# A change to a kernel

A Trainium2 kernel in raw Bass. Each change is traced through the code before it is run; then its result is given, and at the end why.

## The inputs

From the reference program:

~~~python
D_MODEL = 1024
BATCH = 1
SEQ = 2048
DEPTH = 1
D_MIX = D_MODEL
HG_HEADS = 4
HG_DK = 128
HG_DV = 128
HG_WIDTH = HG_HEADS * HG_DV
HG_CHUNK = 64
AT_HEADS = 8
AT_HEAD_DIM = 64
AT_WIDTH = AT_HEADS * AT_HEAD_DIM
DILATED_PATTERNS = ((128, 1), (512, 4), (2048, 16))
ATT_BLOCK = 128
ROPE_THETA = 10000.0
NORM_EPS = 1e-6
IN_SPLITS = (HG_HEADS * HG_DK, HG_HEADS * HG_DK, HG_WIDTH, HG_WIDTH,
             AT_WIDTH, AT_WIDTH, AT_WIDTH, AT_WIDTH)
IN_COLS = sum(IN_SPLITS)
kernel_name = "hgrn2_dilated_attn_parallel_hybrid"
_drawn_inputs = setup_inputs
def setup_inputs(seed: int = 0) -> dict:
    key = jax.random.key(seed)
    ks = jax.random.split(key, 8)
    x = jax.random.normal(ks[0], (BATCH, SEQ, D_MODEL), jnp.float32)
    norm_w = 1.0 + 0.02 * jax.random.normal(ks[1], (DEPTH, D_MODEL), jnp.float32)
    w_in = jax.random.normal(ks[2], (DEPTH, D_MODEL, IN_COLS), jnp.float32) * D_MODEL ** -0.5
    hgrn_lb_logits = 0.5 * jax.random.normal(ks[3], (DEPTH + 1, HG_HEADS * HG_DK), jnp.float32)
    hg_norm_w = 1.0 + 0.02 * jax.random.normal(ks[4], (DEPTH, HG_HEADS * HG_DV), jnp.float32)
    w_out = jax.random.normal(ks[5], (DEPTH, D_MIX, D_MODEL), jnp.float32) * D_MIX ** -0.5
    final_norm_w = 1.0 + 0.02 * jax.random.normal(ks[6], (D_MODEL,), jnp.float32)
    return {"x": x, "norm_w": norm_w, "w_in": w_in, "hgrn_lb_logits": hgrn_lb_logits,
            "hg_norm_w": hg_norm_w, "w_out": w_out, "final_norm_w": final_norm_w}
def setup_inputs(seed=0):
    import zlib
    import numpy as np
    out = dict(_drawn_inputs(seed))
    spreads = {}
    factors = {'norm_w': 4.613, 'hgrn_lb_logits': 2.71, 'hg_norm_w': 7.514, 'final_norm_w': 2.738}
    for name, (base, spread) in spreads.items():
        noise = np.random.default_rng([zlib.crc32(name.encode()), seed]).standard_normal(out[name].shape)
        drawn = base * np.exp(spread * noise) if base else spread * noise
        out[name] = __import__('jax').numpy.asarray(drawn.astype(out[name].dtype))
    for name, factor in factors.items():
        out[name] = (out[name] * factor).astype(out[name].dtype)
    return out
~~~

## The kernel

This version passes the check below. Parts that the changes do not touch are left out, as marked.

~~~python
import itertools
from contextlib import ExitStack
import numpy as np
import concourse.bass as bass
from concourse import mybir
F32 = mybir.dt.float32
F32R = mybir.dt.float32r
I32 = mybir.dt.int32
ALU = mybir.AluOpType
ACT = mybir.ActivationFunctionType
P = 128
SEQ, D = 2048, 1024
KT_N = D // P
TILES = SEQ // P
HG_UNITS, AT_UNITS = 4, 4
DENSE = HG_UNITS
AT_BLOCKS = AT_UNITS * 4
AT_TILES = AT_UNITS * 16
HG_PIECES = 4 * (2 * HG_UNITS + 3)
# ... lines 20 to 25 stand in the diff
AT_SLOTS = 3
MX_SLOTS = 4
BLOCKS = 4
BT = SEQ // BLOCKS
CH = BT // P
HD = 64
EPS = 1e-6
# ... lines 33 to 37 left out
HG_BLOCKS = HG_UNITS * BLOCKS
HG_TILES = ((3, 3, 3, 3), (4, 4, 4, 4), (4, 4, 4, 4), (2, 3, 6, 5))
SPLIT_AT = (1, 4, 7, 10)
# ... lines 41 to 74 left out
def filler_parts():
# ... lines 76 to 80 left out
    return [(kind, n, part) for kind, n in groups for part in range(PARTS)]
def filler_bank(kind, n):
    if n == 0 and kind != "Z":
        return 0 if kind == "A" else 7
    index = 3 * n + {"A": -1, "B": 0, "Z": 4}[kind]
    return 7 if index % 2 else 0
# ... lines 87 to 90 left out
def far_runs(tile):
    runs, kk, many = [], 0, tile // CH % BLOCKS + 1
    while kk < many:
        run = min(many - kk, FAR_SLOTS - far_slot(tile, kk) % FAR_SLOTS)
        runs.append((kk, run))
        kk += run
# ... lines 97 to 103 stand in the diff
    at_dram = nc.dram_tensor("attended", (D // 2, SEQ), F32, kind="Internal").ap()
    wt_dram = nc.dram_tensor("mix_weights", (AT_BLOCKS, 2, 2, BT), F32, kind="Internal").ap()
    stat_dram = nc.dram_tensor("far_stats", (AT_BLOCKS, BT * 4), F32, kind="Internal").ap()
    with ExitStack() as ctx:
        BASE = 1152
        def at(name, start, shape, dt=F32):
            return nc.alloc_sbuf_tensor_at(name, [P] + list(shape), dt, offset=BASE + 4 * start)
        def sem(name):
            return ctx.enter_context(nc.semaphore(name))
        bank = [ctx.enter_context(nc.psum_tensor(f"bank{i}", [P, 512], F32)) for i in range(8)]
        U_HI, U_LO, W_AT, STAGE, IDENT, SG, VG, ROOM_AT, NW = 0, 16384, 32768, 40960, 41984, 42112, 42368, 42880, 57040
        ROOM = NW - ROOM_AT
        u_hi = at("u_hi", U_HI, [KT_N, SEQ], F32R)
        u_lo = at("u_lo", U_LO, [KT_N, SEQ], F32R)
        w_hi = [at(f"w_hi{s}", W_AT + 4096 * s, [KT_N, GC], F32R) for s in range(2)]
        w_lo = [at(f"w_lo{s}", W_AT + 4096 * s + 2048, [KT_N, GC], F32R) for s in range(2)]
        w_raw = at("w_raw", W_AT + 4096 + 2048, [KT_N, GC])
        stage = [at(f"stage{s}", STAGE + 512 * s, [2, GC]) for s in range(2)]
        ident = at("ident", IDENT, [P])
        vg_tile = [at(f"vg_tile{s}", VG + GC * s, [GC]) for s in range(2)]
        sg_tile = [at(f"sg_tile{s}", SG + P * s, [P]) for s in range(2)]
        nw = at("nw", NW, [KT_N])
# ... lines 126 to 129 left out
            def take(self, *shape):
                n = int(np.prod(shape))
                a = room[:, self.at:self.at + n]
                self.at += n
                assert self.at <= ROOM, self.at
                if len(shape) == 2:
                    a = a.rearrange("p (a b) -> p a b", a=shape[0])
                elif len(shape) == 3:
                    a = a.rearrange("p (a b c) -> p a b c", a=shape[0], b=shape[1])
                return a
        r = Room()
        tri = r.take(3 * P).bitcast(I32).rearrange("p (m t) -> p m t", m=3)
        lb_all, omlb_all = r.take(HG_UNITS), r.take(HG_UNITS)
        lb, omlb = r.take(1), r.take(1)
        lb_in, lb_tmp = r.take(2, HG_UNITS), r.take(HG_UNITS)
        half_neg = r.take(16)
        g_all = r.take(HG_UNITS + 1, P)
        g_cur = r.take(P)
        qb, kb, fb, Ab, Rb, Vb = (r.take(BT) for _ in range(6))
        sgq, osq = r.take(BT), r.take(BT)
        base_k, base_q, lev8, lev16, lev32, lev64 = (r.take(BT) for _ in range(6))
# ... lines 151 to 153 left out
        states = [r.take(CH, P) for _ in range(2)]
        tot = {h: r.take(BT // h) for h in (8, 16, 32, 64, 128)}
        vg_blk = [r.take(CH, GC) for _ in range(2)]
        ms_o, rs_o = r.take(CH), r.take(CH)
        p = Room()
        p.at = r.at - 2 * CH * GC - 2 * CH
# ... lines 160 to 170 stand in the diff
        p_near = at("p_near", W_AT + 2048 + 1536, [2, 2 * P])
        near_m = at("near_m", SG, [2 * P])
        o_nf = at("o_nf", VG, [2, BT])
        spot = [VG + 2 * BT]
        def take(name, shape, dt=F32):
            where = spot[0]
            spot[0] += int(np.prod(shape))
            assert spot[0] <= NW, spot[0]
            return at(name, where, shape, dt), where
# ... lines 180 to 182 left out
        r1, _ = take("r1", [BT])
        t2, t2_at = take("t2", [BT])
        t3, _ = take("t3", [BT])
        turned = [at("turned0", t1_at, [2, BT], F32R), at("turned1", t2_at, [2, BT], F32R)]
        tab, tab_at = take("tab", [2, BT])
        wide = at("wide", tab_at, [2, BT])
        far_v, _ = take("far_v", [FAR_SLOTS, P])
        near_v, _ = take("near_v", [NEAR_SLOTS, P])
        p_far, _ = take("p_far", [2, BT])
        far_m, _ = take("far_m", [BT])
        gate, _ = take("gate", [BT])
# ... lines 194 to 197 left out
        w16, _ = take("w16", [2, 2, CH])
# ... lines 199 to 202 left out
        strips = iter([U + SEQ * k + D + 512 * z for U in (U_HI, U_LO) for k in range(KT_N) for z in range(2)])
        def late(name, shape, dt=F32):
            where = [next(strips) for _ in range(int(np.prod(shape)) // 512)]
            assert where[-1] - where[0] < D
            return at(name, where[0], shape, dt)
        mT_hi = [late(f"mT_hi{s}", [KT_N, P], F32R) for s in range(2)]
        mT_lo = [late(f"mT_lo{s}", [KT_N, P], F32R) for s in range(2)]
        xr = [late(f"xr{s}", [D]) for s in range(MX_SLOTS)]
        hh = [late(f"hh{s}", [D]) for s in range(2)]
        hsq, fw = late("hsq", [D]), late("fw", [D])
        at_in = [late(f"at_in{s}", [4, P]) for s in range(AT_SLOTS)]
        mx = [late(f"mx{s}", [D // 2]) for s in range(MX_SLOTS)]
        last_gate = late("last_gate", [BT])
        ms_f, rs_f, o_half = at("ms_f", STAGE, [TILES]), at("rs_f", STAGE + TILES, [TILES]), at("o_half", STAGE + 2 * TILES, [1])
        def gate_of(n):
            return last_gate[:, :] if n == AT_BLOCKS - 1 else gate[:, :]
        def level_bank(l):
            return bank[2] if l < 2 else bank[3]
        def level_cols(l, i):
            first = (0, 256, 0, 256, 384)[l] + 64 * i
            return slice(first, first + 64)
        def y_bank(t, half):
            return ((bank[0], bank[7]) if t == 0 or t % 2 else (bank[3], bank[6]))[half]
        def turn_bank(t):
            return (bank[0], bank[7])[t] if t < 2 else bank[1 + t % 2]
# ... lines 228 to 234 stand in the diff
        gate_done, gated, vg_stored0 = sem("gate_done"), sem("gated"), sem("vg_stored0")
        vg_stored1, q_ready, f_ready = sem("vg_stored1"), sem("q_ready"), sem("f_ready")
        sq_done, f_read, q_read = sem("sq_done"), sem("f_read"), sem("q_read")
        fk_ready, lev_ready, lev_mm = sem("fk_ready"), sem("lev_ready"), sem("lev_mm")
        lev_read, kt_mm, kt_read = sem("lev_read"), sem("kt_mm"), sem("kt_read")
# ... lines 240 to 245 left out
        rs_half, dve_step, pool_step = sem("rs_half"), sem("dve_step"), sem("pool_step")
# ... lines 247 to 271 left out
        x_landed = [x_landed0, x_landed1, sem("x_landed2"), sem("x_landed3")]
# ... lines 273 to 311 left out
        def unit_pieces(v):
            first = HG_PIECES + 2 + 6 * (v - 1)
# ... lines 314 to 317 left out
        def _(sp):
            def after(semaphore, value):
                sp.wait_ge(semaphore, value)
                if not isinstance(value, int):
                    sp.sem_inc(passed_sp, 1)
            def load_piece(n, i):
                if not (isinstance(n, int) and 4 * n + i < 2):
                    after(lo_done, n * 4 + (i - 1))
                sp.dma_start(stage[i % 2][:, :, :],
                             w_groups[bass.ds(n, 1), :, 2 * i:2 * i + 2, :].rearrange("a p k c -> (a p) k c"))\
                    .then_inc(w_landed[i % 2], 16)
            def phase1_store(U, t, values=False):
                if values:
                    after(sig_done, U * 16 + (t + 1))
                    sp.dma_start(v_dram[U - HG_UNITS, t * P:(t + 1) * P, :], vg_tile[t % 2][:, :]).then_inc(vg_stored[t % 2], 16)
                    return
                after(gated, U * 16 + (t + 1))
                sp.dma_start(vg_dram[bass.ds(U, 1), t * P:(t + 1) * P, :].rearrange("a t c -> (a t) c"),
                             vg_tile[t % 2][:, :]).then_inc(vg_stored[t % 2], 16)
            for counted in (q_read, f_read, kt_read, st_ready, out_done0, out_done1, lev_ready, kt_mm,
                            u_mm, osq_done, rs_done, fk_ready, o_mm, out_stored0, out_stored1):
                sp.sem_inc(counted, ONE)
# ... lines 340 to 364 stand in the diff
                after(out_stored[b % 2], u * 32 + (16 * (b // 2) + ONE))
                sp.dma_start(vg_blk[b % 2], vg_dram[u, b * BT:(b + 1) * BT, :].rearrange("(c t) n -> t c n", c=CH))\
                    .then_inc(vg_loaded[b % 2], 16)
            for kind, u, i in HG_STEPS:
                if kind == "N" and u == 0:
                    load_vg(0, 0)
                    load_vg(0, 1)
                elif kind == "G":
                    load_piece(2 * u + 2, i)
                elif kind == "H":
                    load_piece(2 * u + 3, i)
                elif kind == "Z":
                    after((out_done0, out_done1)[i % 2], u * 2 + (i // 2 + 1 + ONE))
                    dst = mixed_dram[i * BT:(i + 1) * BT, u * P:(u + 1) * P]
                    sp.dma_start(dst.rearrange("(c t) n -> t c n", c=CH), vg_blk[i % 2][:, :, P:GC])\
# ... lines 380 to 388 left out
            def load_mixed(t):
                sp.dma_start(mx[t % MX_SLOTS][:, :], mixed_dram[t * P:(t + 1) * P, :]).then_inc(mx_landed[t % MX_SLOTS], 16)
            def load_residual(t):
                sp.dma_start(xr[t % MX_SLOTS][:, :], x[t * P:(t + 1) * P, :]).then_inc(xr_landed[t % MX_SLOTS], 16)
# ... lines 393 to 395 left out
            def store_output(n):
                v, b = divmod(n, BLOCKS)
                sp.dma_start(at_dram[v * P:(v + 1) * P, b * BT:(b + 1) * BT], wide[:, 0, :]).then_inc(comb_stored, 16)
            def load_table(n):
                sp.dma_start(tab[:, :, :], rope[n % BLOCKS]).then_inc(tab_landed, 16)
            def load_unit_piece(piece):
                v, rest = (0, 4 + piece - HG_PIECES) if piece < HG_PIECES + 2 else divmod(piece - HG_PIECES + 4, 6)
                after(lo_done, piece - 1)
                sp.dma_start(stage[piece % 2][:, :, :].rearrange("p a b -> p (a b)"), w_units[v, rest]).then_inc(w_landed[piece % 2], 16)
# ... lines 405 to 416 left out
            def gather_queries(n, h):
                for z in range(2):
                    src = turned[z][32 * h:32 * h + 32, :, :].bitcast(F32).rearrange("p a b -> p (a b)")
                    sp.dma_start(qd[(2 * n + h) % Q_SLOTS][64 * z:64 * z + 64, :, :].bitcast(F32).rearrange("p a b -> p (a b)"),
                                 src[:, None, :].to_broadcast([32, 2, 2 * BT])).then_inc(qd_landed[h], 16)
# ... lines 422 to 426 left out
            sp.dma_start(near_m[:, :], near_mask).then_inc(mask_landed, 16)
            sp.dma_start(far_m[:, :], far_mask).then_inc(mask_landed, 16)
# ... lines 429 to 451 left out
            def store_weights(n):
                after(wt_read, n + 1)
                sp.dma_start(wt_dram[n].rearrange("f h (c t) -> (f h c) t", c=CH), wide[0:16, 1, 0:P]).then_inc(wt_stored, 16)
# ... lines 455 to 460 left out
            for T in range(AT_TILES):
# ... lines 462 to 516 left out
                if T == AT_TILES - 2:
                    sp.dma_start(fw[:, :], final_w).then_inc(fw_landed, 16)
# ... lines 519 to 523 left out
            for t in range(AT_SLOTS, TILES):
# ... lines 525 to 527 left out
                if t >= MX_SLOTS:
# ... lines 529 to 534 left out
                    sp.dma_start(out[z * P:(z + 1) * P, :], hh[z % 2][:, :]).then_inc(fin_stored[z % 2], 16)
# ... lines 536 to 541 left out
            for t in range(TILES - MX_SLOTS, TILES):
                after(fin_done, t + 1)
                sp.dma_start(out[t * P:(t + 1) * P, :], hh[t % 2][:, :]).then_inc(fin_stored[t % 2], 16)
# ... lines 545 to 547 left out
        def _(pe):
            def split_matmuls(dst, lhs_hi, lhs_lo, rhs_hi, rhs_lo, done, pieces=None):
                for k in range(KT_N):
# ... lines 551 to 554 left out
                    last = nc.tensor.matmul(dst, lhs_lo(k), rhs_hi(k), start=False, stop=(k == KT_N - 1))
                    if k == KT_N - 1:
                        last.then_inc(done, 1)
                    yield last
            def run(matmuls):
                for _ in matmuls:
                    pass
            def phase1_tile(U, t, beside):
                if t >= 2:
                    pe.wait_ge(sig_done, U * 16 + (t - 1))
                if beside == "queries":
                    pe.wait_ge(q_read, HG_BLOCKS + ONE)
                if beside == "hgrn" and t % 2:
                    pe.wait_ge(st_ready, steps_before("M", ("T", U - 1, t)) + ONE)
                sl = slice(t * P, (t + 1) * P)
                yield from split_matmuls(vz_bank(t, beside)[:, 0:GC],
                                         lambda k: u_hi[:, k, sl], lambda k: u_lo[:, k, sl],
                                         lambda k: w_hi[0][:, k, :], lambda k: w_lo[0][:, k, :], vz_ready,
# ... lines 573 to 601 stand in the diff
                n = BLOCKS * u + b
                if n == 0:
                    pe.wait_ge(sig_done, TILES)
                sl = slice(b * BT, (b + 1) * BT)
                pe.wait_ge(q_read, u * 4 + (b + ONE))
                yield from split_matmuls(bank[0][:, :], lambda k: w_hi[1][:, k, 0:P], lambda k: w_lo[1][:, k, 0:P],
                                         lambda k: u_hi[:, k, sl], lambda k: u_lo[:, k, sl], q_ready,
                                         u * 8 + 4 if b == 0 else None)
            def forgets(u, b):
                sl = slice(b * BT, (b + 1) * BT)
                pe.wait_ge(f_read, u * 4 + (b + ONE))
                yield from split_matmuls(bank[1][:, :], lambda k: w_hi[1][:, k, P:GC], lambda k: w_lo[1][:, k, P:GC],
                                         lambda k: u_hi[:, k, sl], lambda k: u_lo[:, k, sl], f_ready)
            def scan_block(u, b, beside):
                pe.wait_ge(lev_ready, u * 4 + (b + 1 + ONE))
                pe.wait_ge(kt_read, u * 4 + (b + ONE))
                for c in range(CH):
                    last = nc.tensor.transpose(bank[4][:, c * P:(c + 1) * P], kb[:, c * P:(c + 1) * P], ident[:, :])
# ... lines 620 to 750 left out
            pe.wait_ge(q_read, HG_UNITS * 4 + ONE)
            pe.wait_ge(sig_done, HG_UNITS * 16 + 16)
# ... lines 753 to 759 left out
            def key_tiles(h, T):
                v, t = divmod(T, TILES)
                own = ks[h][:, :]
# ... lines 763 to 904 left out
        def _(act):
            def split_hi(n, i, slot):
                if not (isinstance(n, int) and n == 0):
                    act.wait_ge(w_landed[i % 2], n * 32 + 16 * (i // 2))
                elif i < 2:
                    act.wait_ge(w_landed[i], 16)
                else:
                    act.wait_ge(w_first[i - 2], 16)
                raw = first_raw(i) if isinstance(n, int) and n == 0 else stage[i % 2][:, :, :]
                nc.scalar.copy(w_hi[slot][:, 2 * i:2 * i + 2, :], raw).then_inc(hi_done, 1)
            def split_unit_hi(piece):
                hi, _, raw = dst_of(piece)
                act.wait_ge(w_landed[piece % 2], 16 * (piece // 2))
                nc.scalar.copy(hi, raw).then_inc(hi_done, 1)
            def phase1_tile(U, t, beside):
                vz = vz_bank(t, beside)
                act.wait_ge(vz_ready, U * 16 + (t + 1))
                if not (isinstance(U, int) and U == 0 and t < 2):
                    act.wait_ge(vg_stored[t % 2], U * 128 + 16 * (t // 2))
                if isinstance(U, int) and U >= HG_UNITS:
                    nc.scalar.copy(vg_tile[t % 2][:, :], vz[:, 0:GC]).then_inc(sig_done, 1)
                else:
                    nc.scalar.copy(vg_tile[t % 2][:, :], vz[:, 0:GC])
# ... lines 928 to 952 stand in the diff
                        act.wait_ge(vz_ready, u * 16 + 16)
                    split_hi(2 * u + 2, b, 0)
                elif kind == "W":
                    if b == 0:
                        act.wait_ge(f_ready, u * 4 + 4)
                    split_hi(2 * u + 3, b, 1)
# ... lines 959 to 968 left out
                elif kind == "M":
                    act.wait_ge(kt_mm, u * 4 + (b + 1 + ONE))
                    act.wait_ge(u_mm, u * 4 + (b + ONE))
                    nc.scalar.copy(k_tok.rearrange("p c k -> p (c k)"), bank[4][:, :]).then_inc(kt_read, 1)
# ... lines 973 to 982 left out
            def queries_keys_hi(n):
# ... lines 984 to 986 left out
                nc.scalar.copy(turned[1][:, 0, :], t3[:, :]).then_inc(qk_hi, 1)
# ... lines 988 to 997 left out
            def exps(T, far):
# ... lines 999 to 1001 left out
                for h in range(2):
# ... lines 1003 to 1005 left out
                    nc.scalar.activation(buf, buf, ACT.Exp, scale=-1.0, bias=stt[:, j, h:h + 1],
                                         accum_out=stt[:, j, 2 + h:3 + h]).then_inc(e_done, 1)
            def take_near(T):
                act.wait_ge(pt_mm, 3 * T + 1)
                act.wait_ge(pv_mm, T)
                if T % TILES == 0:
                    nc.scalar.copy(pT[0][:, 1, :], bank[4][:, P:2 * P])
                    nc.scalar.copy(pT[0][:, 3, :], bank[4][:, 3 * P:4 * P]).then_inc(pt_near_far1, 1)
                else:
                    nc.scalar.copy(pT[0][:, :, :].rearrange("p a b -> p (a b)"), bank[4][:, :]).then_inc(pt_near_far1, 1)
            def take_far1(T):
# ... lines 1017 to 1019 left out
                nc.scalar.copy(pT[2][:, 0:g + 1, :].rearrange("p a b -> p (a b)"), bank[4][:, 0:P * (g + 1)]).then_inc(pt_near_far1, 1)
            def take_output(T):
# ... lines 1022 to 1028 left out
                nc.scalar.copy(o_nf[:, :, j * P:(j + 1) * P], bank[6][:, half:half + 2 * P].rearrange("p (f t) -> p f t", f=2)).then_inc(o_read, 1)
# ... lines 1030 to 1033 left out
            def load_out_weights(j):
                act.wait_ge(z_ready, AT_BLOCKS - 3 + j // 4)
                rows = slice(2 * (j % 4), 2 * (j % 4) + 2)
                nc.scalar.dma_start(wo_raw[j // 4][:, rows, :], w_out[j // 4, :, rows, :]).then_inc(wo_landed[j], 16)
            def out_weights_hi(j):
                act.wait_ge(wo_landed[j], 16)
                rows = slice(2 * (j % 4), 2 * (j % 4) + 2)
                nc.scalar.copy(wo_hi[j // 4][:, rows, :], wo_raw[j // 4][:, rows, :]).then_inc(wo_hi_done, 1)
            def mixed_hi(t):
# ... lines 1043 to 1047 left out
                nc.scalar.copy(mT_hi[t % 2][:, 0:4, :].rearrange("p a b -> p (a b)"), turn_bank(t)[:, :]).then_inc(mhi_done, 1)
# ... lines 1049 to 1094 left out
            for t in range(2, TILES + 2):
# ... lines 1096 to 1102 left out
                nc.scalar.activation(hsq[:, :], hh[t % 2][:, :], ACT.Square, accum_out=ms_f[:, t - 2:t - 1]).then_inc(hsq_done, 1)
        @block.gpsimd
        def _(pool):
            def split_lo(n, i, slot):
                pool.wait_ge(hi_done, n * 4 + (i + 1))
                raw = first_raw(i) if isinstance(n, int) and n == 0 else stage[i % 2][:, :, :]
                nc.gpsimd.tensor_tensor(w_lo[slot][:, 2 * i:2 * i + 2, :], raw,
                                        w_hi[slot][:, 2 * i:2 * i + 2, :].bitcast(F32), ALU.subtract)\
                    .then_inc(lo_done, 1)
            def split_unit_lo(piece):
                hi, lo, raw = dst_of(piece)
                pool.wait_ge(hi_done, piece + 1)
                nc.gpsimd.tensor_tensor(lo, raw, hi.bitcast(F32), ALU.subtract).then_inc(lo_done, 1)
            def phase1_tile(U, t, beside):
                z = vg_tile[t % 2][:, P:GC]
                if not (isinstance(U, int) and U >= HG_UNITS):
                    pool.wait_ge(sig_done, U * 16 + (t + 1))
                    nc.gpsimd.tensor_tensor(z, z, sg_tile[t % 2][:, :], ALU.mult).then_inc(gate_done, 1)
                    pool.wait_ge(gate_done, U * 16 + (t + 1))
                    nc.gpsimd.tensor_tensor(z, z, g_cur, ALU.mult).then_inc(gated, 1)
                if beside == "prologue" and t in SPLIT_AT:
                    split_lo(1, SPLIT_AT.index(t), 1)
            nc.gpsimd.memset(ident[:, :], 0.0).then_inc(pool_step, 1)
            nc.gpsimd.memset(half_neg, -0.5).then_inc(pool_step, 1)
            pool.wait_ge(pool_step, 2)
# ... lines 1128 to 1151 stand in the diff
                    pool.wait_ge(gated, u * 16 + 16)
                    nc.gpsimd.tensor_copy(g_cur, g_all[:, u + 1, :]).then_inc(cur_ready, 1)
                    pool.wait_ge(cur_ready, u + 1)
                elif kind == "V":
                    split_lo(2 * u + 2, b, 0)
                elif kind == "W":
                    split_lo(2 * u + 3, b, 1)
                elif kind == "K":
# ... lines 1160 to 1166 left out
                    nc.gpsimd.tensor_scalar(fb, fb, omlb[:, 0:1], lb[:, 0:1], ALU.mult, ALU.add)
                    nc.gpsimd.tensor_scalar(kb, kb, omlb[:, 0:1], None, ALU.mult).then_inc(fk_ready, 1)
                elif kind == "O":
# ... lines 1170 to 1175 left out
                    nc.gpsimd.tensor_scalar(rs_o, ms_o, 1.0 / P, EPS, ALU.mult, ALU.add).then_inc(rs_half, 1)
                    pool.wait_ge(rs_half, u * 4 + (b + 1))
                    nc.gpsimd.tensor_tensor(rs_o, rs_o, half_neg[:, 0:CH], ALU.pow).then_inc(rs_done, 1)
# ... lines 1179 to 1184 left out
            def keys_first(n, pieces):
# ... lines 1186 to 1193 left out
                nc.gpsimd.tensor_tensor(r1[64:128, :].rearrange("p (c m) -> p c m", c=CH), classes(t1[64:128, :]), classes(t3[64:128, :]),
                                        ALU.subtract).then_inc(k_first, 1)
            def keys_second(n):
                pool.wait_ge(b_read, n + 1)
                pool.wait_ge(k_first, n + 1)
                nc.gpsimd.tensor_tensor(t3[64:128, :].rearrange("p (c m) -> p c m", c=CH), classes(t1[64:128, :]), classes(t2[64:128, :]),
                                        ALU.add).then_inc(k_second, 1)
                pool.wait_ge(k_second, n + 1)
            def combine(n):
                pool.wait_ge(wide_landed, 32 * (n + 1))
                pool.wait_ge(o_read, 4 * (n + 1))
                nc.gpsimd.tensor_tensor(wide[:, 0, :], wide[:, 0, :], o_nf[:, 0, :], ALU.mult).then_inc(weighed, 1)
                far = wide[:, 1, :].rearrange("p (m c) -> p m c", c=CH)
                nc.gpsimd.tensor_tensor(far, far, o_nf[:, 1, :].rearrange("p (c m) -> p m c", c=CH), ALU.mult).then_inc(weighed, 1)
                pool.wait_ge(weighed, 2 * n + 2)
                nc.gpsimd.tensor_tensor(wide[:, 0, :], wide[:, 0, :], wide[:, 1, :], ALU.add).then_inc(comb_added, 1)
                pool.wait_ge(z_done, n + 1)
                pool.wait_ge(comb_added, n + 1)
                nc.gpsimd.tensor_tensor(wide[:, 0, :], wide[:, 0, :], gate_of(n), ALU.mult).then_inc(comb_done, 1)
# ... lines 1213 to 1217 left out
            def out_weights_lo(j):
                pool.wait_ge(wo_hi_done, j + 1)
                rows = slice(2 * (j % 4), 2 * (j % 4) + 2)
                nc.gpsimd.tensor_tensor(wo_lo[j // 4][:, rows, :], wo_raw[j // 4][:, rows, :], wo_hi[j // 4][:, rows, :].bitcast(F32),
                                        ALU.subtract).then_inc(wo_lo_pool, 1)
# ... lines 1223 to 1240 left out
            nc.gpsimd.memset(o_half[:, :], -0.5).then_inc(pool_step, 1)
            own += 1
            for t in range(TILES):
                pool.wait_ge(hsq_done, t + 1)
                nc.gpsimd.tensor_scalar(ms_f[:, t:t + 1], ms_f[:, t:t + 1], 1.0 / D, EPS, ALU.mult, ALU.add).then_inc(pool_step, 1)
                own += 1
                pool.wait_ge(pool_step, own)
                nc.gpsimd.tensor_tensor(rs_f[:, t:t + 1], ms_f[:, t:t + 1], o_half[:, :], ALU.pow).then_inc(frs_done, 1)
# ... lines 1249 to 1251 left out
        def _(dve):
# ... lines 1253 to 1259 left out
            def restart():
                settle()
                dve.sem_clear(dve_step)
                count[0] = 0
            def tt(dst, a_, b_, op=ALU.mult):
# ... lines 1265 to 1302 stand in the diff
                    tick(nc.vector.reciprocal(lb_tmp, lb_tmp))
                    settle()
                    tick(tt(lb_all, lb_in[:, 0, :], lb_tmp))
                    settle()
                    tick(nc.vector.tensor_scalar(lb_all, lb_all, 1e-6, 1.0 - 1e-6, ALU.max, ALU.min))
                    settle()
                    nc.vector.tensor_scalar(omlb_all, lb_all, -1.0, 1.0, ALU.mult, ALU.add).then_inc(lb_ready, 1)
            dve.wait_ge(ulo_done, TILES)
# ... lines 1311 to 1321 left out
            def hg_part():
                for kind, u, b in HG_STEPS:
                    if kind == "N" and u > 0:
                        restart()
                    elif kind == "P":
                        dve.wait_ge(sq_done, u * 4 + (b + 1))
                        settle()
                        tt(qb, bank[0][:, :], sgq).then_inc(q_read, 1)
# ... lines 1330 to 1468 left out
            def rope_first(n):
# ... lines 1470 to 1472 left out
                tt(t3[:, :], bk, tab[:, 1, :]).then_inc(sin_done, 1)
                dve.wait_ge(sin_done, n + 1)
                tick(tt(r1[0:64, :], t1[0:64, :], t3[0:64, :], ALU.subtract))
            def rope_second(n):
# ... lines 1477 to 1479 left out
                tt(t1[:, :], bk, tab[:, 0, :]).then_inc(b_read, 1)
                dve.wait_ge(b_read, n + 1)
                tt(t3[0:64, :], t1[0:64, :], t2[0:64, :], ALU.add).then_inc(roped, 1)
            def queries_keys_lo(n):
                dve.wait_ge(qk_hi, n + 1)
                tt(turned[0][:, 1, :], r1[:, :], turned[0][:, 0, :].bitcast(F32), ALU.subtract)
                tt(turned[1][:, 1, :], t3[:, :], turned[1][:, 0, :].bitcast(F32), ALU.subtract).then_inc(qk_lo, 1)
            def lows(T, far):
# ... lines 1488 to 1490 left out
                for h in range(2):
                    first = 2 if j == 0 else 1
                    dve.wait_ge(s_ready, 3 * T + (2 + h if far else first))
# ... lines 1494 to 1500 left out
                    nc.vector.tensor_tensor_reduce(out=dst, in0=src, in1=msk, scale=1.0, scalar=3e38, op0=ALU.add, op1=ALU.min,
                                                   accum_out=stt[:, j, h:h + 1]).then_inc(s_taken, 1)
# ... lines 1503 to 1507 left out
            def differences(n):
# ... lines 1509 to 1516 left out
                tt(eb[:, :, :], top[:, :, :], far[:, :, 0:2], ALU.subtract).then_inc(diff_done, 1)
# ... lines 1518 to 1541 left out
            def mixed_lo(t):
                dve.wait_ge(mhi_done, t + 1)
                tt(mT_lo[t % 2][:, 4:8, :], at_in[t % AT_SLOTS][:, :, :], mT_hi[t % 2][:, 4:8, :].bitcast(F32), ALU.subtract)
                tt(mT_lo[t % 2][:, 0:4, :].rearrange("p a b -> p (a b)"), turn_bank(t)[:, :],
                   mT_hi[t % 2][:, 0:4, :].rearrange("p a b -> p (a b)").bitcast(F32), ALU.subtract).then_inc(mlo_done, 1)
            def residual(z, q):
# ... lines 1548 to 1552 left out
                tt(hh[z % 2][:, cols], y_bank(z, q)[:, :], xr[z % MX_SLOTS][:, cols], ALU.add).then_inc(hsum_done, 1)
# ... lines 1554 to 1559 left out
            for T in range(AT_TILES):
# ... lines 1561 to 1576 left out
                if i == (1 if n == AT_BLOCKS - 1 else 3):
                    dve.wait_ge(th_done, n + 1)
                    nc.vector.scalar_tensor_tensor(out=gate_of(n), in0=gate_of(n), scalar=1.0, in1=bank[filler_bank("Z", n)][:, :],
                                                   op0=ALU.add, op1=ALU.mult).then_inc(z_done, 1)
# ... lines 1581 to 1598 left out
            for t in range(2, TILES + 2):
# ... lines 1600 to 1614 left out
                nc.vector.scalar_tensor_tensor(out=hh[z % 2][:, :], in0=hh[z % 2][:, :], scalar=rs_f[:, z:z + 1], in1=fw[:, :],
                                               op0=ALU.mult, op1=ALU.mult).then_inc(fin_done, 1)
def constants():
# ... lines 1618 to 1620 left out
    rope = np.stack([np.cos(ang), np.sin(ang)], 0).astype(np.float32).reshape(2, BLOCKS, BT, half).transpose(1, 3, 0, 2)
    rope = np.concatenate([rope * np.float32(s) for s in (-(HD ** -0.5), -(HD ** -0.5), 1.0, 1.0)], 1)
# ... lines 1623 to 1626 left out
    step = qi + (CH - 1) * P - np.arange(BT)[None, :]
# ... lines 1628 to 1636 left out
def kernel(x, norm_w, w_in, hgrn_lb_logits, hg_norm_w, w_out, final_norm_w):
    import concourse.bacc as bacc
    from concourse.bass_utils import run_bass_kernel_spmd
    def tiles_of(w):
        return w.reshape(KT_N, P, GC).transpose(1, 0, 2)
    w = np.asarray(w_in)[0].reshape(D, 8, 4, P)
    groups = []
    for U in range(HG_UNITS):
        for pair in ((2, 3), (0, 1)):
            groups.append(tiles_of(np.concatenate([w[:, c, U, :] for c in pair], 1)))
    units = []
    for v in range(AT_UNITS):
        q, k = (w[:, c, v, :].reshape(D, 2, 2, HD // 2) for c in (4, 5))
        kinds = [np.concatenate([z[:, :, s, :].reshape(D, HD) for z in (q, k)], 1) for s in range(2)] + [w[:, 7, v, :]]
        units.append(np.stack([z.reshape(2, 4, P, P).transpose(0, 2, 1, 3).reshape(2, P, 4 * P) for z in kinds]).reshape(6, P, 4 * P))
        if v == 0:
            first = np.concatenate(kinds[:2], 1)
    groups += [tiles_of(w[:, 6, 0:2, :].reshape(D, GC)), tiles_of(first), tiles_of(w[:, 6, 2:4, :].reshape(D, GC))]
    wo = np.asarray(w_out)[0].reshape(KT_N, P, 2, 512).transpose(2, 1, 0, 3)
    g = np.asarray(hg_norm_w)[0].reshape(HG_UNITS, P)
    g = np.concatenate([g, np.ones((1, P), np.float32)], 0)
# ... lines 1658 to 1663 stand in the diff
        "norm_w": np.asarray(norm_w)[0].reshape(KT_N, P).T,
        "gate_g": np.broadcast_to(g[None], (P, HG_UNITS + 1, P)),
        "lb_logits": np.asarray(hgrn_lb_logits).reshape(2, HG_UNITS, P).transpose(2, 0, 1),
        "final_w": np.broadcast_to(np.asarray(final_norm_w)[None], (P, D)),
        "rope": rope, "near_mask": near, "far_mask": far, "tri_masks": tri,
    }
    arrays = {f"in_{k}": np.ascontiguousarray(a) for k, a in arrays.items()}
    nc = bacc.Bacc("TRN2", target_bir_lowering=False, num_devices=1, dynamic_dma_scratch_size=1024)
    args = [nc.dram_tensor(k, a.shape, mybir.dt.from_np(a.dtype), kind="ExternalInput").ap() for k, a in arrays.items()]
    out = nc.dram_tensor("out_0", (SEQ, D), F32, kind="ExternalOutput").ap()
    build(nc, *args, out)
    r = run_bass_kernel_spmd(nc, [arrays], core_ids=[0])
    return r.results[0]["out_0"].reshape(1, SEQ, D)
~~~

## The check

Each version is built for the chip and then run in the instruction-level simulator with its race detector on. The run must end, and the outputs must be finite and agree with the reference within bounds. A version can fail by a data race, a semaphore race, a deadlock, NaN or inf, wrong values, a read of memory that it has not written, or a refusal by the build. The simulator fills memory that was never written with NaN and refuses most reads of bytes that still belong to an earlier tile.

## Change 1, to the kernel above

~~~diff
--- before.py
+++ after.py
@@ -20,6 +20,8 @@
 GC = 256
 PIECES = 4
 X_SLOTS = 4
+XT_SLOTS = 3
+PAIRS = TILES // 2
 Q_SLOTS = 3
 NEAR_SLOTS = 3
 FAR_SLOTS = 6
@@ -97,7 +99,7 @@
     return runs
 def far_loads(tile):
     return sum(len(far_runs(z)) for z in range(tile % 2, tile + 1, 2))
-def build(nc, x, w_groups, w_units, w_out, norm_w, gate_g, lb_logits, final_w, rope, near_mask, far_mask, tri_masks, out):
+def build(nc, x, x_turned, w_groups, w_units, w_out, norm_w, gate_g, lb_logits, final_w, rope, near_mask, far_mask, tri_masks, out):
     vg_dram = nc.dram_tensor("values_gates", (HG_UNITS, SEQ, GC), F32, kind="Internal").ap()
     v_dram = nc.dram_tensor("values", (2, SEQ, GC), F32, kind="Internal").ap()
     mixed_dram = nc.dram_tensor("mixed", (SEQ, D // 2), F32, kind="Internal").ap()
@@ -160,11 +162,11 @@
         xt = [p.take(D) for _ in range(2)]
         p2 = Room()
         p2.at = (3 * P + 2 * HG_UNITS + 2 + 3 * HG_UNITS + 16 + (HG_UNITS + 1) * P + P)
-        xn = [p2.take(D) for _ in range(2)]
+        xT = [p2.take(2, KT_N, P) for _ in range(XT_SLOTS)]
         xsq = p2.take(D)
-        un = [p2.take(KT_N, P) for _ in range(2)]
         xt += [p2.take(D) for _ in range(2)]
         ss, rstd = p2.take(TILES), p2.take(TILES)
+        assert p2.at <= p.at - 2 * D
         z_hi = at("z_hi", W_AT, [KT_N, P], F32R)
         z_lo = at("z_lo", W_AT + 1024, [KT_N, P], F32R)
         pT = [at(f"pT{s}", W_AT + 2048 + 512 * s, [4, P]) for s in range(3)]
@@ -228,7 +230,8 @@
         const_ready, tri_landed, lb_landed = sem("const_ready"), sem("tri_landed"), sem("lb_landed")
         lb_step, lb_ready, g_landed = sem("lb_step"), sem("lb_ready"), sem("g_landed")
         x_landed0, x_landed1, xsq_done = sem("x_landed0"), sem("x_landed1"), sem("xsq_done")
-        rstd_done, xn_done, xT_done = sem("rstd_done"), sem("xn_done"), sem("xT_done")
+        rstd_done, rows_done = sem("rstd_done"), sem("rows_done")
+        xT_first, xT_landed = sem("xT_first"), [sem(f"xT_landed{i}") for i in range(XT_SLOTS)]
         un_done, uhi_done, ulo_done = sem("un_done"), sem("uhi_done"), sem("ulo_done")
         w_landed0, w_landed1, hi_done = sem("w_landed0"), sem("w_landed1"), sem("hi_done")
         lo_done, vz_ready, sig_done = sem("lo_done"), sem("vz_ready"), sem("sig_done")
@@ -340,25 +343,36 @@
             sp.dma_start(nw[:, :], norm_w).then_inc(const_ready, 16)
             def load_x(t):
                 sp.dma_start(xt[t % X_SLOTS], x[t * P:(t + 1) * P, :]).then_inc(x_landed[t % X_SLOTS], 16)
+            def load_pair(q):
+                sp.dma_start(xT[q % XT_SLOTS].rearrange("p t k c -> p t (k c)"),
+                             x_turned[2 * q:2 * q + 2].rearrange("t p c -> p t c")).then_inc(xT_landed[q % XT_SLOTS], 16)
             load_x(0)
+            sp.dma_start(xT[0][:, 0], x_turned[0].rearrange("p (k c) -> p k c", k=KT_N)).then_inc(xT_first, 16)
             load_piece(0, 0)
             load_x(1)
             load_piece(0, 1)
+            sp.dma_start(xT[0][:, 1], x_turned[1].rearrange("p (k c) -> p k c", k=KT_N)).then_inc(xT_landed[0], 16)
             for i in (2, 3):
                 sp.dma_start(first_raw(i), w_groups[0, :, 2 * i:2 * i + 2, :]).then_inc(w_first[i - 2], 16)
             load_x(2)
             load_x(3)
+            load_pair(1)
+            load_pair(2)
             sp.dma_start(lb_in, lb_logits).then_inc(lb_landed, 16)
             sp.dma_start(g_all, gate_g).then_inc(g_landed, 16)
             sp.dma_start(tri, tri_masks).then_inc(tri_landed, 16)
-            for step in range(TILES + 5):
-                if step >= 5:
-                    phase1_store(0, step - 5)
-                if step - 3 in SPLIT_AT:
-                    load_piece(1, SPLIT_AT.index(step - 3))
-                if step + X_SLOTS < TILES:
-                    after(xn_done, step + 1)
-                    load_x(step + X_SLOTS)
+            for t in range(TILES):
+                if t + X_SLOTS < TILES:
+                    after(xsq_done, t + 1)
+                    load_x(t + X_SLOTS)
+                if t % 2 and t // 2 + XT_SLOTS < PAIRS:
+                    after(ulo_done, t + 1)
+                    load_pair(t // 2 + XT_SLOTS)
+                if t >= 1:
+                    phase1_store(0, t - 1)
+                if t - 2 in SPLIT_AT:
+                    load_piece(1, SPLIT_AT.index(t - 2))
+            phase1_store(0, TILES - 1)
             def load_vg(u, b):
                 for z in range(2):
                     after(vg_stored[z], u * 128 + 32 * (b + 1))
@@ -573,29 +587,31 @@
                                          U * 8 if t == 0 else None)
             pe.wait_ge(const_ready, 16 + 1)
             pe.sem_inc(lev_mm, LEVELS)
-            def x_transposes(t):
-                pe.wait_ge(xn_done, t + 1)
-                if t >= 2:
-                    pe.wait_ge(un_done, t - 1)
-                for k in range(KT_N):
-                    last = nc.tensor.transpose(bank[1 + 2 * (t % 2) + k // 4][:, (k % 4) * P:(k % 4 + 1) * P],
-                                               xn[t % 2][:, k * P:(k + 1) * P], ident[:, :])
-                last.then_inc(xT_done, 1)
+            def rstd_rows(t, many):
+                q = t // 2
+                pe.wait_ge(rstd_done, t + many)
+                if q >= 2:
+                    pe.wait_ge(un_done, 2 * (q - 1))
+                for z in range(t, t + many):
+                    last = nc.tensor.transpose(bank[1 + q % 2][:, (z % 2) * P:(z % 2 + 1) * P],
+                                               rstd[:, z:z + 1].to_broadcast([P, P]), ident[:, :])
+                last.then_inc(rows_done, many)
             def idle_transposes(many):
                 for _ in range(many):
                     nc.tensor.transpose(bank[5][:, 0:P], ident[:, :], ident[:, :])
-            idle_transposes(28)
-            x_transposes(0)
+            idle_transposes(20)
+            rstd_rows(0, 1)
             idle_transposes(12)
-            x_transposes(1)
+            rstd_rows(1, 1)
+            idle_transposes(12)
             for t in range(TILES):
-                if 1 <= t < TILES - 2:
-                    x_transposes(t + 2)
+                if t % 2 and t // 2 + 2 < PAIRS:
+                    rstd_rows(t + 3, 2)
                 pe.wait_ge(ulo_done, t + 1)
                 matmuls = phase1_tile(0, t, "prologue")
                 if t == 0:
                     run(itertools.islice(matmuls, 16))
-                    x_transposes(2)
+                    rstd_rows(2, 2)
                 run(matmuls)
             level_ops = [(base_k, base_q), (lev8, lev8), (lev16, lev16), (lev32, lev32), (lev64, lev64)]
             def queries(u, b):
@@ -928,25 +944,33 @@
                     nc.scalar.activation(sg_tile[t % 2][:, :], vz[:, P:GC], ACT.Sigmoid).then_inc(sig_done, 1)
                 if beside == "prologue" and t in SPLIT_AT:
                     split_hi(1, SPLIT_AT.index(t), 1)
-            for step in range(TILES + 4):
-                t = step - 2
-                if 0 <= t < TILES:
-                    act.wait_ge(un_done, t + 1)
-                    nc.scalar.copy(u_hi[:, :, t * P:(t + 1) * P], un[t % 2]).then_inc(uhi_done, 1)
-                if step < TILES:
-                    act.wait_ge(x_landed[step % X_SLOTS], 16 * (step // X_SLOTS + 1))
-                    if step >= 1:
-                        act.wait_ge(xsq_done, step)
-                    nc.scalar.activation(xsq, xt[step % X_SLOTS], ACT.Square,
-                                         accum_out=ss[:, step:step + 1]).then_inc(xsq_done, 1)
-                if step < 3:
-                    for i in ((0,), (1, 2), (3,))[step]:
-                        split_hi(0, i, 0)
-                if step == 3:
+            def square(t):
+                act.wait_ge(x_landed[t % X_SLOTS], 16 * (t // X_SLOTS + 1))
+                if t >= 1:
+                    act.wait_ge(xsq_done, t)
+                nc.scalar.activation(xsq, xt[t % X_SLOTS], ACT.Square, accum_out=ss[:, t:t + 1]).then_inc(xsq_done, 1)
+            def high_parts(t):
+                act.wait_ge(un_done, t + 1)
+                nc.scalar.copy(u_hi[:, :, t * P:(t + 1) * P], xT[t // 2 % XT_SLOTS][:, t % 2]).then_inc(uhi_done, 1)
+            square(0)
+            split_hi(0, 0, 0)
+            square(1)
+            split_hi(0, 1, 0)
+            high_parts(0)
+            square(2)
+            square(3)
+            split_hi(0, 2, 0)
+            split_hi(0, 3, 0)
+            for t in range(1, TILES + 2):
+                if t < TILES:
+                    high_parts(t)
+                if t + 3 < TILES:
+                    square(t + 3)
+                if t == 2:
                     act.wait_ge(lb_step, 2)
                     nc.scalar.activation(lb_in, lb_in, ACT.Exp).then_inc(lb_step, 1)
-                if step >= 4:
-                    phase1_tile(0, step - 4, "prologue")
+                if t >= 2:
+                    phase1_tile(0, t - 2, "prologue")
             for kind, u, b in HG_STEPS:
                 if kind == "V":
                     if b == 0:
@@ -1128,24 +1152,29 @@
             nc.gpsimd.affine_select(out=ident[:, :], in_=ident[:, :], compare_op=ALU.not_equal, fill=1.0,
                                     base=0, pattern=[[-1, P]], channel_multiplier=1).then_inc(const_ready, 1)
             own = 2
-            for step in range(TILES + 4):
-                if step < TILES:
-                    pool.wait_ge(xsq_done, step + 1)
-                    nc.gpsimd.tensor_scalar(ss[:, step:step + 1], ss[:, step:step + 1], 1.0 / D, EPS,
-                                            ALU.mult, ALU.add).then_inc(pool_step, 1)
-                    own += 1
-                    pool.wait_ge(pool_step, own)
-                    nc.gpsimd.tensor_tensor(rstd[:, step:step + 1], ss[:, step:step + 1], half_neg[:, 0:1],
-                                            ALU.pow).then_inc(rstd_done, 1)
-                if step < 3:
-                    for i in ((0,), (1, 2), (3,))[step]:
-                        split_lo(0, i, 0)
-                if step == 3:
-                    pool.wait_ge(g_landed, 16)
-                    nc.gpsimd.tensor_copy(g_cur, g_all[:, 0, :]).then_inc(pool_step, 1)
-                    own += 1
-                if step >= 4:
-                    phase1_tile(0, step - 4, "prologue")
+            def inverse_norms(t, many):
+                nonlocal own
+                pool.wait_ge(xsq_done, t + many)
+                nc.gpsimd.tensor_scalar(ss[:, t:t + many], ss[:, t:t + many], 1.0 / D, EPS, ALU.mult, ALU.add).then_inc(pool_step, 1)
+                own += 1
+                pool.wait_ge(pool_step, own)
+                nc.gpsimd.tensor_tensor(rstd[:, t:t + many], ss[:, t:t + many], half_neg[:, 0:many], ALU.pow).then_inc(rstd_done, many)
+            inverse_norms(0, 1)
+            split_lo(0, 0, 0)
+            inverse_norms(1, 1)
+            split_lo(0, 1, 0)
+            inverse_norms(2, 2)
+            split_lo(0, 2, 0)
+            split_lo(0, 3, 0)
+            pool.wait_ge(g_landed, 16)
+            nc.gpsimd.tensor_copy(g_cur, g_all[:, 0, :]).then_inc(pool_step, 1)
+            own += 1
+            pool.wait_ge(pool_step, own)
+            for t in range(1, TILES + 2):
+                if t % 2 == 0 and t + 3 < TILES:
+                    inverse_norms(t + 2, 2)
+                if t >= 2:
+                    phase1_tile(0, t - 2, "prologue")
             pool.wait_ge(lb_ready, 1)
             for kind, u, b in HG_STEPS:
                 if kind == "N":
@@ -1265,38 +1294,39 @@
                 return nc.vector.tensor_tensor(dst, a_, b_, op)
             def low_parts(t):
                 dve.wait_ge(uhi_done, t + 1)
-                tt(u_lo[:, :, t * P:(t + 1) * P], un[t % 2], u_hi[:, :, t * P:(t + 1) * P].bitcast(F32),
+                tt(u_lo[:, :, t * P:(t + 1) * P], xT[t // 2 % XT_SLOTS][:, t % 2], u_hi[:, :, t * P:(t + 1) * P].bitcast(F32),
                    ALU.subtract).then_inc(ulo_done, 1)
+            def scaled(t, many):
+                q = t // 2
+                first, slot = t % 2, xT[q % XT_SLOTS]
+                if t == 0:
+                    dve.wait_ge(xT_first, 16)
+                else:
+                    dve.wait_ge(xT_landed[q % XT_SLOTS], 16 * (q // XT_SLOTS + 1))
+                dve.wait_ge(rows_done, t + many)
+                for k in range(KT_N):
+                    part = slot[:, first:first + many, k, :]
+                    last = nc.vector.scalar_tensor_tensor(out=part, in0=part, scalar=nw[:, k:k + 1],
+                                                          in1=bank[1 + q % 2][:, first * P:(first + many) * P].rearrange("p (t c) -> p t c", t=many),
+                                                          op0=ALU.mult, op1=ALU.mult)
+                last.then_inc(un_done, many)
             dve.wait_ge(const_ready, 17)
-            for step in range(TILES + 2):
-                t = step - 1
-                if step == 2:
-                    low_parts(0)
-                if 0 <= t < TILES:
-                    dve.wait_ge(xT_done, t + 1)
-                    if t >= 2:
-                        dve.wait_ge(ulo_done, t - 1)
-                    for q in range(2):
-                        last = tt(un[t % 2][:, 4 * q:4 * q + 4, :],
-                                  bank[1 + 2 * (t % 2) + q][:, :].rearrange("p (k t) -> p k t", k=4),
-                                  nw[:, 4 * q:4 * q + 4, None].to_broadcast([P, 4, P]))
-                    last.then_inc(un_done, 1)
-                if step < TILES:
-                    dve.wait_ge(rstd_done, step + 1)
-                    if step >= 2:
-                        dve.wait_ge(xT_done, step - 1)
-                    nc.vector.tensor_scalar(xn[step % 2], xt[step % X_SLOTS], rstd[:, step:step + 1], None,
-                                            ALU.mult).then_inc(xn_done, 1)
-                t = step - 2
-                if t >= 1:
-                    low_parts(t)
-                if step == 2:
-                    dve.wait_ge(lb_landed, 16)
-                    nc.vector.tensor_tensor(lb_tmp, lb_in[:, 0, :], lb_in[:, 1, :], ALU.max).then_inc(lb_step, 1)
-                    dve.wait_ge(lb_step, 1)
-                    nc.vector.tensor_tensor(lb_in, lb_in, lb_tmp[:, None, :].to_broadcast([P, 2, HG_UNITS]),
-                                            ALU.subtract).then_inc(lb_step, 1)
-                if step == 5:
+            scaled(0, 1)
+            low_parts(0)
+            scaled(1, 1)
+            scaled(2, 2)
+            low_parts(1)
+            dve.wait_ge(lb_landed, 16)
+            nc.vector.tensor_tensor(lb_tmp, lb_in[:, 0, :], lb_in[:, 1, :], ALU.max).then_inc(lb_step, 1)
+            dve.wait_ge(lb_step, 1)
+            nc.vector.tensor_tensor(lb_in, lb_in, lb_tmp[:, None, :].to_broadcast([P, 2, HG_UNITS]),
+                                    ALU.subtract).then_inc(lb_step, 1)
+            for q in range(1, PAIRS):
+                if q + 1 < PAIRS:
+                    scaled(2 * q + 2, 2)
+                low_parts(2 * q)
+                low_parts(2 * q + 1)
+                if q == 2:
                     dve.wait_ge(lb_step, 3)
                     tick(tt(lb_tmp, lb_in[:, 0, :], lb_in[:, 1, :], ALU.add))
                     settle()
@@ -1658,6 +1688,7 @@
     rope, near, far, tri = constants()
     arrays = {
         "x": np.asarray(x)[0],
+        "x_turned": np.asarray(x)[0].reshape(TILES, P, KT_N, P).transpose(0, 3, 2, 1).reshape(TILES, P, D),
         "w_groups": np.stack(groups),
         "w_units": np.stack(units),
         "w_out": wo,
~~~

### Trace

1. The diff, in order.
- Constants `XT_SLOTS = 3` and `PAIRS = 8`; `build` gains the input `x_turned`.
- Room: `xn` and `un` go, `xT` (three slots of [2, 8, 128]) comes, plus an assert.
- Semaphores: `xn_done` and `xT_done` go; `rows_done`, `xT_first` and `xT_landed[3]` come.
- SP: pair loads are added, and the prologue loop is rewritten over `t` (x loads, pair loads, `phase1_store`, `load_piece`).
- PE: x transposes become transposes of broadcast `rstd`, into banks 1 and 2.
- ACT: `square` and `high_parts`, with a new order of steps.
- Pool: `inverse_norms`, some of it in pairs.
- DVE: `scaled` works in place on `xT`; the `lb` steps move.
- Host: `x_turned` is formed.

2. Space. `p2.at` starts at 384+8+2+12+16+640+128 = 1190. `xT` takes 6144, giving 7334; `xsq` gives 8358, two `xt` give 10406, and `ss` and `rstd` give 10438. The bound is `r.at - 2056`, where `vg_blk` starts. The printed takes before it give 8358 after `lev64`, then 1024 for `states` and 124 for `tot`: 9506 plus lines 151 to 153. `k_tok` and other buffers stand in those lines, so the sum cannot be formed. At least 932 words are needed there, and ROOM = 14160 allows up to about 2598.

3. Layout of `x_turned`. The reshape is [tile, c, k, p], transposed to [tile, p, k, c]. Row p of a tile holds x[c, k*128+p], which is what the old transposes produced. `scaled` multiplies by `nw[:, k]` and by bank rows. A transpose of `rstd[:, z:z+1].to_broadcast([P, P])` gives out[i, c] = rstd[c], the same on each partition i. The values agree.

4. DVE operands. In `scaled`, `in0` is SBUF, `in1` is PSUM and the scalar is an SBUF pointer. One tensor input from PSUM is what the Trainium skill's PSUM page permits. The operation is in place with identical patterns.

5. Could PE write bank 1 + q % 2 while DVE reads it? `rstd_rows` for q ≥ 2 waits `un_done` ≥ 2(q-1), which counts pair q-2, the earlier user of that bank. For q = 0, `rstd_rows(1, 1)` may write columns 128..255 of bank 1 while `scaled(0, 1)` reads columns 0..127. `rows_done` is 1 after `rstd_rows(0, 1)`; PE then runs 12 idle transposes and waits only `rstd_done` ≥ 2. No wait on `un_done` stands there for q = 0. The PSUM page says that two engines in one bank and quadrant at once collide, whatever the columns. This is a possible overlap, depending on how long Pool takes to deliver the second `rstd`; it stays open.

6. `xT` slots. `load_pair(3)` goes into slot 0 at t = 1 after `ulo_done` ≥ 2. That is after DVE's `low_parts(0)` and `low_parts(1)`, each of which waited `uhi_done`, so ACT has read too. The last pair load is t = 9, pair 7, slot 1, after `ulo_done` ≥ 10, when pair 4 is finished. Landing counts: pair 3 waits `xT_landed[0]` ≥ 32, made by tile 1's half load and then pair 3. These close.

7. Pool counts. `inverse_norms` covers 0, 1, (2, 3), then t = 2, 4, ..., 12 give 4, 6, ..., 14. All sixteen are covered, and `own` follows each increment of `pool_step`. `xt` is now read only by `square`, so `load_x(t + 4)` after `xsq_done` ≥ t+1 is ordered.

8. The SP loop against ACT: can the order of stores and piece loads block? Each step reads:
`if t >= 1: phase1_store(0, t - 1)`
`if t - 2 in SPLIT_AT: load_piece(1, SPLIT_AT.index(t - 2))`
- t = 1: `phase1_store(0, 0)` waits `gated` ≥ 1.
- t = 2: store 1 waits `gated` ≥ 2.
- t = 3: store 2 waits `gated` ≥ 3; only then does `load_piece(1, 0)` issue, since 3 - 2 = 1 is in (1, 4, 7, 10).
`gated` reaches 3 from Pool's `phase1_tile` of tile 2, which first waits `sig_done` ≥ 3. ACT's sigmoid of tile 2 gives that.

9. Where does ACT stand then? Its loop index 3 runs `phase1_tile(0, 1, "prologue")`. After the sigmoid of tile 1 it meets `if beside == "prologue" and t in SPLIT_AT: split_hi(1, SPLIT_AT.index(t), 1)`, so `split_hi(1, 0, 1)`. With n = 1, i = 0 it executes `act.wait_ge(w_landed[0], n * 32 + 16 * (i // 2))`, that is ≥ 32.

Who raises `w_landed[0]`? `load_piece(0, 0)` gives 16. Pieces (0, 2) and (0, 3) count on `w_first` instead, which explains the formula having no extra 16. The second 16 is `load_piece(1, 0)` itself. The printed `sem_inc` seeding list names neither `w_landed` nor `gated`.

10. The cycle. ACT is held in tile 1 until `load_piece(1, 0)` lands. SP issues that only after store 2, which needs `gated` = 3. Pool needs `sig_done` = 3 for it, which ACT gives in tile 2, after its wait. Pool itself is held earlier still: in tile 1 its `split_lo(1, 0, 1)` waits `hi_done` ≥ 5, which that same blocked `split_hi` would give.

Could another queue issue the load? `load_piece` is SP code, and a `wait_ge` on SP holds what follows. In the old loop the load for tile 1 stood at step 4, when `step >= 5` had not yet allowed any store; for tile 4 it stood at step 7, after store 2. The margin of two tiles has become a lag of one tile past the split tile.

11. Other places. The wait of `load_piece(1, 0)`, `lo_done` ≥ 3, is met. PE's `rstd_rows(t + 3, 2)` at odd t needs `square(t + 4)`, at ACT index t+1, after tile t-2, so that part alone has no cycle. The `lb` wait chain 1, 2, 3 is ordered.

12. Weighing. The bank 1 overlap of step 5 depends on timing and may not occur. The cycle SP, ACT, Pool of steps 8 to 10 occurs on every schedule, already at SP's t = 3. The run is forecast to stop there with `w_landed[0]` at 16 and `gated` at 2 at most.

Verdict before the run: it deadlocks (chance of passing: 4 in 100).

### Result

The version failed with a data race.

~~~text
PsumBankConflict: PSUM bank conflict (core 0): PE WRITE(bank1) and the earlier DVE READ(bank1) both use PSUM bank 1, partitions 0-31, and nothing orders them: the earlier instruction is DVE instruction #8 and engine PE is only synchronized with DVE instructions through #0.
Prior Instruction I-13987 : DVE TensorScalarPtr out=[dt.float32@room_64_set+2086:[[14160, 128], [1, 128]]] in=[dt.float32@room_64_set+2086:[[14160, 128], [1, 128]], dt.float32@nw_63_set+7:[[8, 128], [1, 1]], dt.float32@bank1_set:[[512, 128], [1, 128]]] op0=AluOpType.mult reverse0=False op1=AluOpType.mult reverse1=False apply_transpose=False is_tensor_scalar_addr=False is_scalar_tensor_tensor=True is_tensor_tensor_scan=False negate_second_output=False  update:S[un_done]++1
Current Instruction I-1380 :  PE Matmult wait:S[rstd_done]>=2 out=[dt.float32@bank1_set+128:[[512, 128], [1, 128]]] in=[dt.float32@ident_58_set:[[128, 128], [1, 128]], dt.float32@room_64_set+10423:[[14160, 128], [0, 128]]] start_tensor_calc=True stop_tensor_calc=True is_transpose=True tile_size=(128, 128) tile_position=(0, 0)  update:S[rows_done]++1
~~~

## Trying a fix

Step 5 found it: the PE write at `bank1_set+128` is `rstd_rows(1, 1)`, waiting only `rstd_done`>=2; DVE #8 is the last read of `scaled(0, 1)`, updating `un_done`. PE needs `un_done`>=1. The cycle of steps 8 to 10 also holds; `load_piece(1, 0)` must precede store 2.

~~~diff
--- before.py
+++ after.py
@@ -371,6 +371,6 @@
                 if t >= 1:
                     phase1_store(0, t - 1)
-                if t - 2 in SPLIT_AT:
-                    load_piece(1, SPLIT_AT.index(t - 2))
+                if t in SPLIT_AT:
+                    load_piece(1, SPLIT_AT.index(t))
             phase1_store(0, TILES - 1)
             def load_vg(u, b):
@@ -593,4 +593,6 @@
                 if q >= 2:
                     pe.wait_ge(un_done, 2 * (q - 1))
+                elif t == 1:
+                    pe.wait_ge(un_done, 1)
                 for z in range(t, t + many):
                     last = nc.tensor.transpose(bank[1 + q % 2][:, (z % 2) * P:(z % 2 + 1) * P],
~~~

`scaled(0, 1)` needs only `rows_done`>=1 and `xT_first`, so the new wait ends and orders its bank 1 reads before PE's second write. The load for split tile s now follows store s-1, before ACT blocks in tile s; its `lo_done` counts 3, 4, 5, 6 come from earlier splits. Pair loads and norms show no further cycle. The remaining risk is reuse of the room or a bank in left-out lines. Chance of passing: 85 in 100.

The patched version passed the check.

The run confirms both hunks together. Neither was tested alone, so the move of `load_piece` is not proven necessary, and nothing ran on a chip. The wait cures the bank 1 fault. It gives up letting tile 1's rows transpose overlap `scaled(0, 1)`; the change's design stays. The forecast's "needs only `rows_done`>=1 and `xT_first`" is false: `dve.wait_ge(const_ready, 17)` also stands ahead. The cycle is gone because nothing that SP waits for up to the load for split tile s comes from ACT after ACT's wait for that load in tile s.

## Why change 1 failed

A TensorE write and a VectorE read in one PSUM bank and quadrant must be ordered, even at different columns; here nothing ordered `rstd_rows(1, 1)` and `scaled(0, 1)`. Before the change, `bank[1 + 2 * (t % 2) + k // 4]` gave tiles 0 and 1 separate banks, and from t = 2 a wait on `un_done` guarded reuse.

A chip could be harmed: the Trainium skill's PSUM page gives an error and mostly wrong reads when TensorE and VectorE overlap in one bank and quadrant. Actual overlap here was not run.

The trace in hindsight. Step 12 went wrong. Step 5 had the exact pair and left it open as depending on Pool's delay; step 12 then said the overlap "depends on timing and may not occur". That assumed the check needs a physical overlap, but it asks whether anything orders the two accesses, so the report does not hang on Pool's delay. It also comes early: `rstd_rows(1, 1)` stands before `phase1_tile(0, 0, "prologue")` on PE, while the deadlock of steps 8 to 10 needs tile 1's results.

The cycle in steps 8 to 10 holds by the printed code, but no run showed it. The patched version lacks it: with `if t in SPLIT_AT:`, `load_piece(1, 0)` issues at t = 1, ahead of `phase1_store(0, 2)`.

To carry over. When a change packs two tiles' PSUM results into one bank, check that the second write and the other engine's read of the first tile are ordered, one way or the other, wherever they share a quadrant, whatever the columns; under this check an unordered pair fails without timing luck, and it must be ranked by where it stands in the queues.
